# A change to a kernel

A Trainium2 kernel in raw Bass. Each change is traced through the code before it is run; then its result is given, and at the end why.

## The inputs

From the reference program:

~~~python
D_MODEL = 1024
BATCH = 1
SEQ = 1024
DEPTH = 1
CHUNK = 128
A_WIDTH = D_MODEL
A_GROUPS = 8
A_GROUP_DIM = A_WIDTH // A_GROUPS
N_HEADS = 16
HEAD_DIM = 64
B_WIDTH = N_HEADS * HEAD_DIM
DILATED_PATTERNS = ((128, 1), (512, 4), (2048, 16))
BLOCK = 128
N_BRANCHES = 2
EPS = 1e-6
NEG_INF = -1e30
IN_COLS = 3 * A_WIDTH + 4 * B_WIDTH + N_BRANCHES * D_MODEL
DEPTH_2 = 2
N_A = DEPTH_2 // 2
N_B = DEPTH_2 - N_A
EXPAND = 2
D_INNER = EXPAND * D_MODEL
SSM_HEAD_DIM = 64
SSM_HEADS = D_INNER // SSM_HEAD_DIM
N_GROUPS = 4
HEADS_PER_GROUP = SSM_HEADS // N_GROUPS
D_STATE = 128
CONV_K = 4
CONV_DIM = D_INNER + 2 * N_GROUPS * D_STATE
IN_PROJ_DIM = 2 * D_INNER + 2 * N_GROUPS * D_STATE + SSM_HEADS
DT_MIN = 0.001
DT_MAX = 0.1
SB_HEAD_DIM = 64
SB_HEADS = D_MODEL // SB_HEAD_DIM
SB_WIDTH = SB_HEADS * SB_HEAD_DIM
SB_BLOCK = 128
PLE_DIM = 256
NORM_EPS = 1e-6
_drawn_inputs = setup_inputs
def setup_inputs(seed=0):
    out = dict(first_inputs(seed))
    for name, value in second_inputs(seed + 1).items():
        if name != "x":
            out[name + "_2"] = value
    return out
def setup_inputs(seed=0):
    import zlib
    import numpy as np
    out = dict(_drawn_inputs(seed))
    spreads = {}
    factors = {'g_v': 6.271,
     'm_conv_b_2': 5.911,
     'kv_norm_2': 4.08,
     'k_norm_2': 8.0,
     's_norm_2': 4.242,
     'q_norm_2': 8.0,
     'ple_norm_2': 5.928}
    for name, (base, spread) in spreads.items():
        noise = np.random.default_rng([zlib.crc32(name.encode()), seed]).standard_normal(out[name].shape)
        drawn = base * np.exp(spread * noise) if base else spread * noise
        out[name] = __import__('jax').numpy.asarray(drawn.astype(out[name].dtype))
    for name, factor in factors.items():
        out[name] = (out[name] * factor).astype(out[name].dtype)
    return out
~~~

## The kernel

This version passes the check below. Parts that the changes do not touch are left out, as marked.

~~~python
from contextlib import ExitStack
import numpy as np
import concourse.bass as bass
from concourse import mybir
F32 = mybir.dt.float32
F32R = mybir.dt.float32r
ALU = mybir.AluOpType
ACT = mybir.ActivationFunctionType
P = 128
S = 1024
DM = 1024
KT = DM // P
NC = S // P
H = 512
EPS = 1e-6
HEADS = 16
HD = 64
PAIRS = HEADS // 2
NEG = -1e30
GROUPS = 4
GT = 4
# ... lines 22 to 38 left out
class Kernel:
    def __init__(self, nc, ctx, io):
        self.nc, self.io = nc, io
        self.taken = []
        def sb(name, shape, dt=F32):
            return ctx.enter_context(nc.sbuf_tensor(name, shape, dt))
        self.ones = sb("ones", [P, P])
        self.ident = sb("ident", [P, P])
        self.vec = sb("vec", [P, N_VEC])
        self.eps = sb("eps", [P, 1])
# ... lines 49 to 54 left out
        self.whi = sb("whi", [P, 2, 8, P], F32R)
        self.wlo = sb("wlo", [P, 2, 8, P], F32R)
        self.w_land = [ctx.enter_context(nc.semaphore(f"w_land{s}")) for s in range(2)]
        self.w_hi = ctx.enter_context(nc.semaphore("w_hi"))
        self.w_lo = ctx.enter_context(nc.semaphore("w_lo"))
    def semaphores(self, prefix):
        def sem(name):
            self.taken.append(self.nc.alloc_semaphore(prefix + name))
# ... lines 63 to 68 left out
    def gain(self, name, k):
        return self.vec[:, VEC[name] + k:VEC[name] + k + 1]
# ... lines 71 to 76 left out
        n0, count = FIRST[stage], STAGES[stage]
# ... lines 78 to 82 left out
    def split_hi(self, act, lap, s):
        act.wait_ge(self.w_land[s], 16 * lap + 16)
        act.activation(self.whi[:, s, :, :], self.wraw[:, s, :, :], ACT.Copy).then_inc(self.w_hi, 1)
    def split_lo(self, dve, lap, s):
        dve.wait_ge(self.w_hi, 2 * lap + (s + 1))
        dve.tensor_tensor(self.wlo[:, s, :, :], self.wraw[:, s, :, :],
                          self.whi[:, s, :, :].bitcast(F32), ALU.subtract).then_inc(self.w_lo, 1)
    def products(self, pe, out, s, w0, k, xhi, xlo, half, start, stop):
        cols = slice(half * H, half * H + H)
        pe.matmul(out, self.whi[:, s, w0, :], xhi[:, k, cols], start=start, stop=False)
        pe.matmul(out, self.whi[:, s, w0, :], xlo[:, k, cols], start=False, stop=False)
        return pe.matmul(out, self.wlo[:, s, w0, :], xhi[:, k, cols], start=False, stop=stop)
    def dense(self, pe, out, s, xhi, xlo, x_ready=None):
        for k in range(KT):
            if x_ready is not None:
                pe.wait_ge(x_ready, k + 1)
# ... lines 99 to 104 stand in the diff
            act.activation(xhi[:, k, :], src[:, k, :], ACT.Copy).then_inc(done, 1)
        else:
            act.activation(xhi[:, k, :], src[:, k, :], ACT.Copy, scale=self.gain(gain, k)).then_inc(done, 1)
    def tile_lo(self, dve, xlo, xhi, src, k, gain, hi_done, done):
        dve.wait_ge(hi_done, k + 1)
        high = xhi[:, k, :].bitcast(F32)
        if gain is None:
            dve.tensor_tensor(xlo[:, k, :], src[:, k, :], high, ALU.subtract).then_inc(done, 1)
        else:
            dve.scalar_tensor_tensor(xlo[:, k, :], src[:, k, :], self.gain(gain, k), high,
                                     ALU.mult, ALU.subtract).then_inc(done, 1)
# ... lines 116 to 147 left out
    def norm_root(self, act, sums, features, sums_done, root_done):
        act.wait_ge(sums_done, 1)
        act.activation(self.root[:, :], sums[:, 0:NC], ACT.Sqrt, scale=1.0 / features,
                       bias=self.eps[:, 0:1]).then_inc(root_done, 1)
# ... lines 152 to 165 left out
def stage_v(K, block, D, x_sb, xhi, xlo, vN):
    nc, n0 = K.nc, FIRST["v"]
    with ExitStack() as ctx:
        sem = K.semaphores("v_")
        turned = ctx.enter_context(nc.psum_tensor("v_turned", [P, S], F32))
        sums = ctx.enter_context(nc.psum_tensor("v_sums", [P, H], F32))
        scaled = ctx.enter_context(nc.sbuf_tensor("v_scaled", [P, 2, S], F32))
        x_hi, x_lo, sq_done, acc_done = sem("x_hi"), sem("x_lo"), sem("sq"), sem("acc")
        sums_done, root_done, rtok_done = sem("sums"), sem("root"), sem("rtok")
        spread_done, r_done = sem("spread"), sem("r")
        mm, evac, gelu, vsq, vacc = sem("mm"), sem("evac"), sem("gelu"), sem("vsq"), sem("vacc")
# ... lines 177 to 329 left out
def stage_ug(K, block, before, D, xhi, xlo, vN, yhi, ylo):
    nc, io, n0 = K.nc, K.io, FIRST["ug"]
    ends, steps = before
    with ExitStack() as ctx:
# ... lines 334 to 341 left out
        mm, u_scaled, g_scaled, u_gelu, g_silu = sem("mm"), sem("us"), sem("gs"), sem("gelu"), sem("silu")
        ws_land, bs_land, select_go = sem("ws_land"), sem("bs_land"), sem("select_go")
        wm_done, v_scaled, mix, biased, uy, y_done = sem("wm"), sem("vs"), sem("mix"), sem("biased"), sem("uy"), sem("y")
        y_hi, y_lo = sem("y_hi"), sem("y_lo")
# ... lines 346 to 441 left out
    nc, n0 = K.nc, FIRST["pa"]
# ... lines 443 to 445 left out
        mm, g_scaled, g_sig, m_done, spilled = sem("mm"), sem("gs"), sem("sig"), sem("merged"), sem("spilled")
# ... lines 447 to 502 left out
        return dict(mm=mm, g_scaled=g_scaled, spilled=spilled)
# ... lines 504 to 517 left out
def half_done_slot(c, half):
    return SLOT_OF[(2 * c + half) * KT + KT - 1]
def stage_attention(K, block, before, D, xhi, xlo, stack, out, y_first, gates):
    nc, io = K.nc, K.io
    name = "att"
    n0 = FIRST[name]
    TK, TQ, TV, TG = range(4)
    with ExitStack() as ctx:
        sem = K.semaphores(name + "_")
        sb = lambda n, shape: ctx.enter_context(nc.sbuf_tensor(f"{name}_{n}", shape, F32))
# ... lines 528 to 547 left out
        dn, evac = sem("dn"), sem("evac")
# ... lines 549 to 586 left out
        def _(pool):
# ... lines 588 to 606 left out
            def split(p, c):
                K.split_lo(pool, 2 * p + (n0 // 2 + c // 2), c % 2)
# ... lines 609 to 727 left out
        def _(act):
            def split(p, c):
                if not (isinstance(p, int) and p == 0 and c < 2):
                    act.wait_ge(dn, 8 * p + (2 * c - 2))
                K.split_hi(act, 2 * p + (n0 // 2 + c // 2), c % 2)
# ... lines 733 to 768 left out
            def pair(p, q, more):
                for slot in range(19):
# ... lines 771 to 784 left out
                    if more:
                        if slot == half_done_slot(TK, 1) + 1:
# ... lines 787 to 789 left out
                    if slot == half_done_slot(2, 1) + 1:
                        split(p + 2, 0)
                    if more and slot == 18:
                        high_v(p + 1, 1 - q, 0)
                if more:
                    high_v(p + 1, 1 - q, 1)
                part_y(p, 7)
            split(0, 2)
            high(0, 0, TK)
            split(0, 3)
            high(0, 0, TQ)
            split(1, 0)
            for g in range(2):
# ... lines 803 to 808 stand in the diff
                cols = slice(half * H, half * H + H)
                dve.wait_ge(dn, 8 * p + (2 * c + half + 1))
                if c == TK and not (p == 0):
# ... lines 812 to 815 left out
                if c == TQ and p < PAIRS:
# ... lines 817 to 820 left out
            def low_q(p, q, h):
                dve.wait_ge(q_hi, p + 1)
                rows_h = slice(HD * h, HD * h + HD)
                dve.tensor_tensor(stack[HD - HD * h:P - HD * h, q, h, :], qT[rows_h, :],
                                  stack[rows_h, q, h, :].bitcast(F32), ALU.subtract).then_inc(q_lo, 1)
# ... lines 826 to 836 left out
            def normalise(p, r):
                h, i = ROWS[r]
                dve.wait_ge(ex, 16 * p + (r + 1))
                dve.reciprocal(rinv[:, r:r + 1], rsum[:, r:r + 1]).then_inc(ri, 1)
                dve.wait_ge(ri, 16 * p + (r + 1))
                row = rows[:, ROW_AT[r]:ROW_AT[r] + (i + 1) * P]
                dve.tensor_scalar(row, row, rinv[:, r:r + 1], None, ALU.mult).then_inc(even, 1)
            def low_v(p, q, g):
                dve.wait_ge(v_hi, 2 * p + (g + 1))
                v = pV[:, :].rearrange("p (c d) -> p c d", d=P)
                dve.tensor_tensor(v0[:, 4 * g:4 * g + 4, HD:P], v[:, :, 0:HD],
                                  v0[:, 4 * g:4 * g + 4, 0:HD].bitcast(F32), ALU.subtract)
                dve.tensor_tensor(v1[:, q, 4 * g:4 * g + 4, 0:HD], v[:, :, HD:P],
                                  v1[:, q, 4 * g:4 * g + 4, HD:P].bitcast(F32), ALU.subtract).then_inc(v_lo, 1)
            def low_weights(p, u, g):
# ... lines 852 to 854 left out
                dve.tensor_tensor(w_low[:, n % 2, 0:cols], turned[n % 2][:, 0:cols],
                                  w_high[:, n % 2, 0:cols].bitcast(F32), ALU.subtract).then_inc(t_lo, 1)
            def add_y(p, u):
                h, j = u // 4, BLOCKS[u % 4]
                rows_h = slice(HD * h, HD * h + HD)
                dve.wait_ge(y_part, 8 * p + (u + 1))
                if u == 0:
                    dve.wait_ge(y_free, p + 1)
                dve.tensor_tensor(y_sb[rows_h, 2 * P * j:2 * P * j + 2 * P], pO[rows_h, 0:2 * P],
# ... lines 864 to 875 stand in the diff
                        for half in range(2):
                            if half_done_slot(c, half) + 1 == slot:
                                scale(p + 1, 1 - q, c, half)
                    if more:
# ... lines 880 to 882 left out
                    if more and slot == 18:
                        low_v(p + 1, 1 - q, 0)
                scale(p + 1, 1 - q, 3, 1)
                if more:
# ... lines 887 to 896 left out
                    for h in range(2):
                        low_q(0, 0, h)
            for g in range(2):
# ... lines 900 to 905 stand in the diff
    HALF = KT // 2
    with ExitStack() as ctx:
        sem = K.semaphores("pb_")
        D2, D3, D4 = (ctx.enter_context(nc.psum_tensor(f"pb_D{i}", [P, S], F32)) for i in (2, 3, 4))
        late = [t[:, :] for t in (D, D2, D3, D4)]
# ... lines 911 to 913 left out
        y_hi, y_lo, y_land = sem("y_hi"), sem("y_lo"), [sem(f"y_land{k}") for k in range(HALF)]
        mm, g_scaled, g_sig, prod, m_done, a_land = sem("mm"), sem("gs"), sem("sig"), sem("prod"), sem("merged"), sem("a_land")
# ... lines 916 to 933 left out
        def _(pe):
            def gate_tile(i):
                if i == 0:
                    pe.sem_inc(mm, 1)
                else:
                    pe.wait_ge(K.w_lo, 2 * i + (n0 + 1))
                    pe.wait_ge(g_scaled, i)
                    K.dense(pe, D[:, :], 0, xhi, xlo).then_inc(mm, 1)
            def early_tile(i):
# ... lines 943 to 949 stand in the diff
                    pe.wait_ge(g_scaled, HALF)
                if i == HALF + 1:
                    pe.wait_ge(prod, HALF)
                K.dense(pe, late[i - HALF], i % 2, yhi, ylo).then_inc(mm, 1)
# ... lines 954 to 959 left out
        def _(act):
            def early_tile(i):
                act.wait_ge(g_scaled, i + 1)
                act.activation(gate, gate, ACT.Sigmoid).then_inc(g_sig, 1)
                for s in range(2):
                    act.wait_ge(mm, 2 * i + s + 1)
                    K.split_hi(act, i + (n0 // 2 + 1), s)
            def late_tile(i):
                act.wait_ge(g_land[i % 2], 16 * ((i - HALF) // 2) + 16)
                act.activation(loaded_gate[i % 2], loaded_gate[i % 2], ACT.Sigmoid).then_inc(g_sig, 1)
                act.wait_ge(mm, HALF + i + 1)
                K.split_hi(act, n0 // 2 + HALF + (i - HALF) // 2 + 1, i % 2)
                for n in MERGED_PARTS[i]:
# ... lines 973 to 979 stand in the diff
                K.tile_hi(act, yhi, y, k, None, y_hi)
            for i in range(HALF):
# ... lines 982 to 985 left out
        def _(dve):
# ... lines 987 to 992 left out
            def early_tile(i):
# ... lines 994 to 996 left out
                K.split_lo(dve, i + (n0 // 2 + 1), 0)
                dve.wait_ge(mm, 2 * i + 2)
                merge_tile(i, gate, D2[:, :])
                K.split_lo(dve, i + (n0 // 2 + 1), 1)
            def late_tile(i):
                dve.wait_ge(mm, HALF + i + 1)
                merge_tile(i, loaded_gate[i % 2], late[i - HALF])
                K.split_lo(dve, n0 // 2 + HALF + (i - HALF) // 2 + 1, i % 2)
                for n in MERGED_PARTS[i]:
                    dve.wait_ge(o_hi, n + 1)
                    k = (HALF + n) % KT
# ... lines 1008 to 1014 stand in the diff
                early_tile(i)
            for i in range(HALF, KT):
                late_tile(i)
        return dict(mm=mm, prod=prod, o_lo=o_lo)
SH = 32
GH = SH // GROUPS
# ... lines 1021 to 1027 left out
class Decay:
    def __init__(self, nc, ctx, parts):
        sb = lambda n, shape, dt=F32: ctx.enter_context(nc.sbuf_tensor("decay_" + n, shape, dt))
        self.hi, self.lo, self.gain = parts
        self.tri, self.head, self.expA = sb("tri", [P, P]), sb("head", [P, 2, SH]), sb("expA", [P, SH])
def stage_out(K, block, before, f_sb, xhi, xlo, x_dram, decay):
    nc, io, n0, name = K.nc, K.io, FIRST["out"], "out"
    with ExitStack() as ctx:
        sem = K.semaphores(name + "_")
        D = ctx.enter_context(nc.psum_tensor(name + "_D", [P, 2, S], F32))
        raw = ctx.enter_context(nc.sbuf_tensor("decay_raw", [P, KT, SH], F32))
        mm, added = sem("mm"), sem("added")
        order = [(KT // 2 + i) % KT for i in range(KT)]
        sq_done, acc_done, landed, w_done = sem("sq"), sem("acc"), sem("landed"), sem("w_done")
# ... lines 1042 to 1050 left out
        def _(sp):
            sp.wait_ge(before["mm"], 3 * KT // 2)
            sp.dma_start(raw[:, :, :], io["w_dt"][:, :, :]).then_inc(landed, 16)
            sp.dma_start(decay.head[:, :, :], io["dt_head"][:, :].partition_broadcast(P)).then_inc(landed, 16)
            sp.dma_start(decay.tri[:, :], io["causal"][:, :]).then_inc(landed, 16)
# ... lines 1056 to 1068 left out
        def _(pe):
            for n in range(KT):
# ... lines 1071 to 1082 left out
                elif n < KT - 1:
                    K.dense(pe, D[:, n % 2, :], n % 2, xhi, xlo).then_inc(mm, 1)
# ... lines 1085 to 1111 left out
def stage_ssm(K, block, before, xhi, xlo, f_sb, decay, dt, dte, acum, e_acum, e_end, acum_dram):
    nc, io, n0 = K.nc, K.io, FIRST["ssm"]
    out_mm, out_added, out_acc, x_free, add_tile = before
    with ExitStack() as ctx:
        sem = K.semaphores("ssm_")
        sb = lambda n, shape, dt=F32: ctx.enter_context(nc.sbuf_tensor("ssm_" + n, shape, dt))
        D = ctx.enter_context(nc.psum_tensor("ssm_D", [P, S], F32))
# ... lines 1119 to 1131 left out
        yhi = sb("yhi", [P, GT, S], F32R)
# ... lines 1133 to 1141 left out
        ylo = sb("ylo", [P, GT, S], F32R)
# ... lines 1143 to 1149 left out
        dn, evac = sem("dn"), sem("evac")
# ... lines 1151 to 1156 left out
        silu, yz, y_hi, y_lo = sem("silu"), sem("yz"), sem("y_hi"), sem("y_lo")
# ... lines 1158 to 1161 left out
        x_hi, x_lo, dt_mm, copied, stored = sem("x_hi"), sem("x_lo"), sem("dt_mm"), sem("copied"), sem("stored")
# ... lines 1163 to 1357 left out
        def _(act):
            def split(g, m, outs):
                act.wait_ge(dn, OUTS * g + outs)
                K.split_hi(act, 7 * g + (n0 // 2 + m // 2), m % 2)
# ... lines 1362 to 1399 left out
            def group(g):
# ... lines 1401 to 1446 left out
                for k in range(GT - 1):
                    act.wait_ge(yz_early, 3 * g + (k + 1))
                    high_y(k, slice(0, Y_EARLY)).then_inc(y_hi_early, 1)
                for k in range(GT - 1):
                    act.wait_ge(yz, 4 * g + (k + 1))
                    high_y(k, slice(Y_EARLY, S)).then_inc(y_hi, 1)
# ... lines 1453 to 1456 left out
                high_y(GT - 1, slice(0, S)).then_inc(y_hi, 1)
                square_y(2)
                square_y(GT - 1)
# ... lines 1460 to 1466 stand in the diff
            for g in range(GROUPS):
                group(g)
        @block.vector
        def _(dve):
            def split(g, m):
                K.split_lo(dve, 7 * g + (n0 // 2 + m // 2), m % 2)
            def scale(g, o, dst, half):
                cols = slice(half * H, half * H + H)
                dve.wait_ge(dn, OUTS * g + (o + 1))
# ... lines 1476 to 1481 left out
            def start():
                for k in range(KT):
                    if k == KT - 1:
                        add_tile(dve, k)
                    dve.wait_ge(x_hi, k + 1)
                    dve.scalar_tensor_tensor(xlo[:, k, :], f_sb[:, k, :], decay.gain[:, k:k + 1],
                                             xhi[:, k, :].bitcast(F32), ALU.mult, ALU.subtract).then_inc(x_lo, 1)
# ... lines 1489 to 1583 left out
            def group(g):
# ... lines 1585 to 1611 left out
                for slot in range(10):
# ... lines 1613 to 1623 left out
                    if slot == 7:
                        dve.wait_ge(y_turned, 8 * g + 7)
                        for k in range(GT - 1):
                            gate_y(k, slice(0, Y_EARLY)).then_inc(yz_early, 1)
# ... lines 1628 to 1638 left out
                for k in range(GT - 1):
                    dve.wait_ge(y_hi, 4 * g + (k + 1))
                    low_y(k, late).then_inc(y_lo, 1)
# ... lines 1642 to 1644 left out
                gate_y(GT - 1, slice(0, S)).then_inc(yz, 1)
                split(g, 11)
                dve.wait_ge(y_hi, 4 * g + GT)
                low_y(GT - 1, slice(0, S)).then_inc(y_lo, 1)
# ... lines 1649 to 1660 left out
                for j in range(KT):
                    for half in range(2):
                        cols = slice(half * H, half * H + H)
                        dve.wait_ge(dn, OUTS * g + (20 + 2 * j + half + 1))
                        dve.tensor_tensor(tmp[:, cols], banks[2 * j + half], Rg[:, cols],
# ... lines 1666 to 1672 stand in the diff
            for q in (xd, y_done, y_turned):
                dve.sem_inc(q, 1)
            start()
            for g in range(GROUPS):
                group(g)
        @block.gpsimd
        def _(pool):
            def group(g):
                for c in range(STEPS):
# ... lines 1682 to 1686 left out
                    for b in ([0, 1] if c == 0 else [c + 1] if c + 1 < NC else []):
                        pool.wait_ge(row_land[b % 2], 64 * g + (16 * (b // 2) + 16))
                        pool.sem_inc(select_go, 1)
                        pool.affine_select(out=E[b % 2], in_=E[b % 2], compare_op=ALU.is_ge, fill=NEG, base=0,
# ... lines 1691 to 1696 stand in the diff
                q_parts=16, q_square=16, q_sum=17)
def stage_embed(K, block, xhi, xlo, f_sb, unused):
    nc, io, name = K.nc, K.io, "ple0"
    n0 = FIRST[name]
    KP = 2
    with ExitStack() as ctx:
        sem = K.semaphores(name + "_")
        sb = lambda n, shape, dt=F32: ctx.enter_context(nc.sbuf_tensor(f"{name}_{n}", shape, dt))
        D = ctx.enter_context(nc.psum_tensor(name + "_D", [P, 2, S], F32))
        pP = ctx.enter_context(nc.psum_tensor(name + "_pP", [P, 2, S], F32))
        p_raw, p_hi, p_lo = unused[:, 0:KP, :], sb("p_hi", [P, KP, S], F32R), sb("p_lo", [P, KP, S], F32R)
        w_raw = unused[:, KP:2 * KP, :].rearrange("p a (b m) -> p (a b) m", m=P)
        w_raw = w_raw.rearrange("p (j k) m -> p j k m", k=KP)
        w_hi, w_lo = sb("w_hi", [P, KT, KP, P], F32R), sb("w_lo", [P, KT, KP, P], F32R)
# ... lines 1711 to 1713 left out
        landed, parts, p_lows = sem("landed"), sem("parts"), sem("p_lows")
        mm, pm, scaled, sig, gated, added = sem("mm"), sem("pm"), sem("scaled"), sem("sig"), sem("gated"), sem("added")
        x_hi, x_lo, sq_done, acc_done = sem("x_hi"), sem("x_lo"), sem("sq"), sem("acc")
# ... lines 1717 to 1719 left out
        def sigmoid(act, n):
            s = n % 2
            act.wait_ge(scaled, n + 1)
            act.activation(gate[:, s, :], gate[:, s, :], ACT.Sigmoid).then_inc(sig, 1)
# ... lines 1724 to 1746 left out
        def _(sp):
            sp.dma_start(p_raw[:, :, :], io["pT"][0].rearrange("(k p) t -> p k t", p=P)).then_inc(landed, 16)
            sp.dma_start(w_raw[:, :, :, :], io["w_ple"][0].rearrange("j p k m -> p j k m")).then_inc(landed, 16)
            K.load_ahead(sp, name)
        @block.tensor
        def _(pe):
            def embed(j):
                s = j % 2
                if j >= 2:
                    pe.wait_ge(gated, j - 1)
                for k in range(KP):
                    for half in range(2):
                        cols = slice(half * H, half * H + H)
                        pe.matmul(pP[:, s, cols], w_hi[:, j, k, :], p_hi[:, k, cols], start=k == 0, stop=False)
                        pe.matmul(pP[:, s, cols], w_hi[:, j, k, :], p_lo[:, k, cols], start=False, stop=False)
                        last = pe.matmul(pP[:, s, cols], w_lo[:, j, k, :], p_hi[:, k, cols],
                                         start=False, stop=k == KP - 1)
                last.then_inc(pm, 1)
            for j in range(KT):
                s = j % 2
                if j == KT - 1:
                    embed(j)
# ... lines 1769 to 1784 stand in the diff
                    last = K.products(pe, D[:, 1, half * H:half * H + H], 1, k, k, xhi, xlo, half, k == 0, k == KT - 1)
                last.then_inc(x_free if k < KT - 1 else mm, 1)
        @block.scalar
# ... lines 1788 to 1802 stand in the diff
        @block.gpsimd
        def _(pool):
            for n in range(1, KT - 2):
                sum_square(pool, n)
        @block.vector
# ... lines 1808 to 1823 stand in the diff
        steps = dict(sigmoid=sigmoid, square=square, sum_square=sum_square, scale=scale, weigh=weigh)
        return ends, steps
def stage_stick(K, block, before, xhi, xlo, f_sb, f_dram, stack, out, embed):
# ... lines 1827 to 1829 left out
    n0 = FIRST[name]
    TK, TV, TQ, TG = range(4)
    with ExitStack() as ctx:
        sem = K.semaphores(name + "_")
        sb = lambda n, shape: ctx.enter_context(nc.sbuf_tensor(f"{name}_{n}", shape, F32))
        ps = lambda n, cols: ctx.enter_context(nc.psum_tensor(f"{name}_{n}", [P, cols], F32))
        D = ps("D", S)
# ... lines 1837 to 1850 left out
        keep = sb("keep", [P, 2, S + 1])
        rows = sb("rows", [P, ROW_COLS])
        k_root, k_inv = sb("k_root", [P, 16]), sb("k_inv", [P, 16])
# ... lines 1854 to 1859 stand in the diff
        kRaw, square, kN = K.sq[:, 0, :], K.sq[:, 1, :], K.sq[:, 1, :]
        dn, evac = sem("dn"), sem("evac")
        v_turn, v_hi, v_lo = sem("v_turn"), sem("v_hi"), sem("v_lo")
# ... lines 1863 to 1866 left out
        landed, masks, w_gain, recip = sem("landed"), sem("masks"), sem("w_gain"), sem("recip")
        turn, t_hi, t_lo, pv = sem("turn"), sem("t_hi"), sem("t_lo"), sem("pv")
        y_part, y_add, y_out, silu, gated = sem("y_part"), sem("y_add"), sem("y_out"), sem("silu"), sem("gated")
        x_hi, x_lo, sums_done, root_done = sem("x_hi"), sem("x_lo"), sem("sums"), sem("root")
# ... lines 1871 to 1881 left out
        def _(sp):
            sp.wait_ge(ends["added"], KT)
            sp.dma_start(select[:, :], io["select"][:, :]).then_inc(landed, 16)
# ... lines 1885 to 1895 left out
            sp.wait_ge(qk, 16 * (PAIRS - 1))
# ... lines 1897 to 1903 left out
            for j in range(KT):
                sp.wait_ge(e_copy, 2 * j + 2)
                sp.dma_start(embed[j, :, :], K.sq[:, j % 2, :]).then_inc(e_left[j % 2], 16)
                if j == KT - 3:
                    sp.wait_ge(qk, 16 * PAIRS)
# ... lines 1909 to 1913 left out
        def output_parts(act, k):
            if k < KT - 1:
                act.wait_ge(y_land[k], 16)
            else:
                act.wait_ge(y_out, PAIRS)
            if k == KT // 2:
                act.wait_ge(e_mm, 2 * KT)
            src = f_sb[:, k, :] if k < KT - 1 else y_sb[:, :]
            act.activation(xhi[:, k, :], src, ACT.Copy).then_inc(o_hi, 1)
        def output_low_parts(dve, k):
            src = f_sb[:, k, :] if k < KT - 1 else y_sb[:, :]
            dve.wait_ge(o_hi, k + 1)
            dve.tensor_tensor(xlo[:, k, :], src, xhi[:, k, :].bitcast(F32), ALU.subtract).then_inc(o_lo, 1)
        @block.tensor
        def _(pe):
# ... lines 1929 to 1955 left out
            def head_sums(p, which):
                pe.wait_ge(squared, 2 * p + (which + 1))
                if which == 1:
                    pe.wait_ge(v_lo, 2 * p + 2)
                elif not (p == 0):
                    pe.wait_ge(rooted, 2 * p)
                for c in range(NC):
                    last = pe.matmul(pV[:, 2 * c:2 * c + 2], square[:, c * P:c * P + P], select[:, :],
                                     start=True, stop=True)
                last.then_inc(summed, 1)
# ... lines 1966 to 2023 left out
            def embed_half(n):
                j, half = n // 2, n % 2
                if n == 0:
                    pe.wait_ge(e_low, 2)
                    pe.wait_ge(evac, 8 * PAIRS + 2)
# ... lines 2029 to 2037 left out
            def pair(p, q, more):
                u = 0
                for slot in range(19):
                    if slot < 16:
                        score(p, q, slot)
                    if not more:
                        for n in EMBED_HALVES.get(slot, ()):
                            embed_half(n)
                    if more:
                        units(p + 1, u, u + UNITS[slot])
# ... lines 2048 to 2056 stand in the diff
            pe.wait_ge(ends["scaled"], KT - 1)
            pe.wait_ge(K.w_lo, n0 + 1)
            for half in range(2):
# ... lines 2060 to 2072 left out
            pe.wait_ge(masks, 4)
# ... lines 2074 to 2077 left out
        def _(act):
            def split(p, c):
                if not (isinstance(p, int) and p == 0 and c < 2):
                    act.wait_ge(dn, 8 * p + (2 * c - 2))
                if not (isinstance(p, int) and p == PAIRS):
                    act.wait_ge(w_gain, 4 * p + (c + 1))
                K.split_hi(act, 2 * p + (n0 // 2 + c // 2), c % 2)
# ... lines 2085 to 2098 left out
            def root_of(p, which):
                act.wait_ge(summed, 2 * p + (which + 1))
                act.activation((q_root if which else k_root)[:, :], pV[:, 0:16], ACT.Sqrt, scale=1.0 / HD,
                               bias=K.eps[:, 0:1]).then_inc(rooted, 1)
# ... lines 2103 to 2120 left out
            AUX = dict(k_parts=lambda p, q: high(p, q, TK), q_parts=lambda p, q: high(p, q, TQ),
                       k_square=lambda p, q: square_of(p, q, 0), q_square=lambda p, q: square_of(p, q, 1),
                       k_sum=lambda p, q: root_of(p, 0), q_sum=lambda p, q: root_of(p, 1),
# ... lines 2124 to 2126 left out
            def gate(p, q):
                act.wait_ge(evac, 8 * p + 10)
                act.wait_ge(v_turn, 2 * p + 2)
                act.activation(K.acc[:, :], gT[:, q, :], ACT.Sigmoid).then_inc(silu, 1)
# ... lines 2131 to 2172 left out
            def pair(p, q, more):
                for slot in range(19):
# ... lines 2175 to 2180 left out
                    if slot == 1:
                        gate(p, q)
                        split(p + 1, 1)
                    if not more:
                        if slot in (2, 3):
                            act.wait_ge(e_land, 32)
                            act.wait_ge(dn, 8 * PAIRS)
# ... lines 2188 to 2200 stand in the diff
                        output_parts(act, k)
            act.sem_inc(sig, 1)
            act.wait_ge(ends["mm"], KT - 1)
            split(0, 0)
            for k in range(KT - 1):
                act.wait_ge(ends["x_free"], k + 1)
                K.tile_hi(act, xhi, f_sb, k, None, x_hi)
            steps["sigmoid"](act, KT - 1)
            act.wait_ge(ends["mm"], KT)
            split(0, 1)
            steps["square"](act, KT - 1)
            K.tile_hi(act, xhi, f_sb, KT - 1, None, x_hi)
            K.norm_root(act, pV, DM, sums_done, root_done)
            act.wait_ge(masks, 4)
# ... lines 2215 to 2220 left out
        def _(dve):
            def split(p, c):
                K.split_lo(dve, 2 * p + (n0 // 2 + c // 2), c % 2)
            def scale(p, q, c, half):
                cols = slice(half * H, half * H + H)
                dve.wait_ge(dn, 8 * p + (2 * c + half + 1))
# ... lines 2227 to 2233 left out
            def products(p, r):
# ... lines 2235 to 2238 left out
                dve.tensor_tensor_scan(k, k, first[:, S - n:S][:, ::-1], 0.0, ALU.mult, ALU.max).then_inc(scan, 1)
            def low_v(p, q, g):
# ... lines 2241 to 2244 left out
                dve.tensor_tensor(v1[:, q, 4 * g:4 * g + 4, 0:HD], v[:, :, HD:P],
                                  v1[:, q, 4 * g:4 * g + 4, HD:P].bitcast(F32), ALU.subtract).then_inc(v_lo, 1)
            def low_weights(p, u, g):
# ... lines 2248 to 2250 left out
                dve.tensor_tensor(w_low[:, n % 2, 0:cols], turned[n % 2][:, 0:cols],
                                  w_high[:, n % 2, 0:cols].bitcast(F32), ALU.subtract).then_inc(t_lo, 1)
# ... lines 2253 to 2264 left out
            def norm_k(p, g):
                dve.wait_ge(k_spread, 2 * p + (g + 1))
                k = kRaw[:, g * H:g * H + H]
                dve.scalar_tensor_tensor(k, k, gains[:, 0:1], pV[:, :], ALU.mult, ALU.mult).then_inc(k_done, 1)
# ... lines 2269 to 2274 left out
            def low_q(p, q, h):
                dve.wait_ge(q_hi, p + 1)
                rows_h = slice(HD * h, HD * h + HD)
                dve.tensor_tensor(stack[HD - HD * h:P - HD * h, q, h, :], qT[rows_h, :],
                                  stack[rows_h, q, h, :].bitcast(F32), ALU.subtract).then_inc(q_lo, 1)
# ... lines 2280 to 2293 left out
            def ahead(p, q, slot):
# ... lines 2295 to 2302 left out
                if slot == half_done_slot(1, 1) + 1:
                    split(p, 3)
                aux(p, q, slot)
            def pair(p, q, more):
                for slot in range(19):
# ... lines 2308 to 2313 left out
                    if not more and slot == 2:
                        split(p + 1, 1)
                    if not more and slot in (3, 4):
                        dve.wait_ge(e_high, slot - 2)
                        dve.tensor_tensor(e_lo[slot - 3], e_raw[slot - 3], e_hi[slot - 3].bitcast(F32),
# ... lines 2319 to 2329 stand in the diff
                        output_low_parts(dve, k)
            dve.sem_inc(evac, 2)
            dve.sem_inc(t_lo, 2)
            dve.sem_inc(y_add, 1)
            split(0, 0)
            for k in range(KT - 2):
                K.tile_lo(dve, xlo, xhi, f_sb, k, None, x_hi, x_lo)
            steps["scale"](dve, KT - 1)
            K.tile_lo(dve, xlo, xhi, f_sb, KT - 2, None, x_hi, x_lo)
            steps["weigh"](dve, KT - 1)
            split(0, 1)
            steps["sum_square"](dve, KT - 1)
# ... lines 2342 to 2354 stand in the diff
        @block.gpsimd
        def _(pool):
            def gain(p, c):
                n = (p + (n0 // 4)) * 2 + c // 2
                pool.wait_ge(K.w_land[c % 2], 16 * n + 16)
                g = K.vec[:, VEC["kv_norm"]:VEC["kv_norm"] + KT] if c in (TK, TV) else \
                    K.vec[:, VEC["s_norm"]:VEC["s_norm"] + KT]
                tile = K.wraw[:, c % 2, :, :]
                pool.tensor_tensor(tile, tile, g.unsqueeze(2).to_broadcast([P, KT, P]), ALU.mult).then_inc(w_gain, 1)
            def weigh(p, r):
# ... lines 2365 to 2369 left out
                pool.tensor_tensor(row, row,
                                   keep[:, r % 2, S - n + 1:S + 1], ALU.mult).then_inc(ex, 1)
# ... lines 2372 to 2377 left out
            def low_k(p, q):
# ... lines 2379 to 2381 left out
                for h in range(2):
                    rows_h = slice(HD * h, HD * h + HD)
                    pool.tensor_tensor(k_low[rows_h, h, :], kT[rows_h, :],
                                       stack[rows_h, q, 2 + h, :].bitcast(F32), ALU.subtract).then_inc(k_lo, 1)
# ... lines 2386 to 2423 left out
            pool.wait_ge(masks, 4)
# ... lines 2425 to 2450 left out
    nc, n0 = K.nc, FIRST["sout"]
    with ExitStack() as ctx:
        sem = K.semaphores("sout_")
        D = ctx.enter_context(nc.psum_tensor("sout_D", [P, 2, S], F32))
        mm, added, sq_done, acc_done, x_free = sem("mm"), sem("added"), sem("sq"), sem("acc"), sem("x_free")
# ... lines 2456 to 2515 left out
def stage_last(K, block, before, xhi, xlo, h, product, embed, out):
    nc, io, name = K.nc, K.io, "ple1"
    n0 = FIRST[name]
    ends, steps = before
    with ExitStack() as ctx:
        sem = K.semaphores(name + "_")
        D = ctx.enter_context(nc.psum_tensor(name + "_D", [P, 2, S], F32))
        spread = ctx.enter_context(nc.psum_tensor(name + "_spread", [P, S], F32))
        sums = ctx.enter_context(nc.psum_tensor(name + "_sums", [P, H], F32))
        gate = K.sq
        mm, scaled, sig, gated, added = sem("mm"), sem("scaled"), sem("sig"), sem("gated"), sem("added")
        x_hi, x_lo, sums_done, root_done = sem("x_hi"), sem("x_lo"), sem("sums"), sem("root")
# ... lines 2528 to 2601 left out
def bass_program(nc, io, out):
    with ExitStack() as ctx:
        K = Kernel(nc, ctx, io)
        def tensors(stack, *names, dt=F32):
            return [stack.enter_context(nc.sbuf_tensor(n, [P, KT, S], dt)) for n in names]
# ... lines 2607 to 2609 left out
        embed = nc.dram_tensor("embed", (KT, P, S), F32, kind="Internal").ap()
# ... lines 2611 to 2614 left out
        with ExitStack() as b1:
# ... lines 2616 to 2618 left out
            with ExitStack() as b2:
# ... lines 2620 to 2622 left out
                with nc.Block() as block:
                    with nc.psum_tensor("a_D", [P, 2, S], F32) as D:
# ... lines 2625 to 2627 left out
                        with ExitStack() as b3:
                            yhi, ylo = tensors(b3, "ya_hi", "ya_lo", dt=F32R)
# ... lines 2630 to 2634 left out
                with nc.Block() as block, ExitStack() as b3:
                    with bank, ExitStack() as b4:
                        yhi, ylo = tensors(b4, "yb_hi", "yb_lo", dt=F32R)
                        before = stage_pb(K, block, D, xhi, xlo, y_dram, y, yhi, ylo, branch_a, gates, y)
                    with ExitStack() as shared:
                        parts = [shared.enter_context(nc.sbuf_tensor("decay_" + n, [P, KT, SH], F32R)) for n in ("hi", "lo")]
                        parts.append(shared.enter_context(nc.sbuf_tensor("decay_gain", [P, KT], F32)))
# ... lines 2642 to 2648 left out
                with nc.Block() as block:
                    with nc.sbuf_tensor("ple_in", [P, 4, S], F32) as unused:
# ... lines 2651 to 2693 left out
    put("q_g", np.tile(a["q_norm_2"][0], 2))
    put("k_g", np.tile(a["k_norm_2"], 2))
# ... lines 2696 to 2714 left out
~~~

## The check

Each version is built for the chip and then run in the instruction-level simulator with its race detector on. The run must end, and the outputs must be finite and agree with the reference within bounds. A version can fail by a data race, a semaphore race, a deadlock, NaN or inf, wrong values, a read of memory that it has not written, or a refusal by the build. The simulator fills memory that was never written with NaN and refuses most reads of bytes that still belong to an earlier tile. The race detector takes semaphore waits and drains, with what follows from them, as order. Queue order serves between TensorE's matmuls and transposes, except in the row-tile case below; on another engine it does not order a compute instruction's write after an earlier compute instruction's read, whatever the distance. It also counts as data races, when nothing orders them, two engines on one PSUM bank and 32-partition quadrant, reads included; two matmuls from different row tiles of one tiling mode into one bank and quadrant; and two Pool instructions in which different Q7 cores both read or both write the same 16 partitions, the cores being counted from each operand's start partition. A wait on an engine's compute instruction covers its earlier compute instructions. Most reads of SBUF or PSUM bytes last written under another tensor's name are refused, padding included.

## Change 1, to the kernel above

~~~diff
--- before.py
+++ after.py
@@ -99,6 +99,18 @@
             for half in range(2):
                 last = self.products(pe, out[:, half * H:half * H + H], s, k, k, xhi, xlo, half,
                                      k == 0, k == KT - 1)
+        return last
+    def dense_by_parts(self, pe, out, s, xhi, xlo, hi_ready, lo_ready):
+        for k in range(KT):
+            pe.wait_ge(hi_ready, k + 1)
+            for half in range(2):
+                cols = slice(half * H, half * H + H)
+                pe.matmul(out[:, cols], self.whi[:, s, k, :], xhi[:, k, cols], start=k == 0, stop=False)
+                pe.matmul(out[:, cols], self.wlo[:, s, k, :], xhi[:, k, cols], start=False, stop=False)
+            pe.wait_ge(lo_ready, k + 1)
+            for half in range(2):
+                cols = slice(half * H, half * H + H)
+                last = pe.matmul(out[:, cols], self.whi[:, s, k, :], xlo[:, k, cols], start=False, stop=k == KT - 1)
         return last
     def tile_hi(self, act, xhi, src, k, gain, done):
         if gain is None:
@@ -803,6 +815,7 @@
                 high_v(0, 0, g)
             for p in range(PAIRS):
                 pair(p, p % 2, p < PAIRS - 1)
+            split(PAIRS + 1, 1)
         @block.vector
         def _(dve):
             def scale(p, q, c, half):
@@ -864,12 +877,14 @@
                                   part[rows_h, :], ALU.add).then_inc(y_add, 1)
             def pair(p, q, more):
                 for slot in range(19):
-                    if 1 <= slot <= 16:
+                    if 1 <= slot < 16:
                         normalise(p, slot - 1)
                     if slot in range(5, 19, 2):
                         add_y(p, slot // 2 - 2)
                     for unit, g in turns_of(slot - 1):
                         low_weights(p, unit, g)
+                    if slot == 16:
+                        normalise(p, 15)
                     if slot < 16:
                         add_bias(p, slot)
                     for c in range(4):
@@ -900,6 +915,8 @@
                 low_v(0, 0, g)
             for p in range(PAIRS):
                 pair(p, p % 2, p < PAIRS - 1)
+            dve.wait_ge(dn, 8 * (PAIRS + 1) + 1)
+            K.split_lo(dve, 2 * (PAIRS + 1) + n0 // 2, 1)
 MERGED_PARTS = {4: (0, 1, 2), 5: (3, 4), 6: (5,), 7: (6, 7)}
 def stage_pb(K, block, D, xhi, xlo, y_dram, y, yhi, ylo, spill, gates, merged):
     nc, n0 = K.nc, FIRST["pb"] + 4
@@ -943,7 +960,10 @@
                 pe.wait_ge(K.w_lo, 2 * i + (n0 + 2))
                 if i >= 1:
                     pe.wait_ge(prod, i)
-                K.dense(pe, D2[:, :], 1, yhi, ylo, y_lo if i == 0 else None).then_inc(mm, 1)
+                if i == 0:
+                    K.dense_by_parts(pe, D2[:, :], 1, yhi, ylo, y_hi, y_lo).then_inc(mm, 1)
+                else:
+                    K.dense(pe, D2[:, :], 1, yhi, ylo).then_inc(mm, 1)
             def late_tile(i):
                 pe.wait_ge(K.w_lo, n0 + HALF + i + 1)
                 if i == HALF:
@@ -973,7 +993,6 @@
                     act.wait_ge(m_done, n + 2)
                     k = (HALF + n) % KT
                     act.activation(xhi[:, k, :], merged[:, k, :], ACT.Copy).then_inc(o_hi, 1)
-            K.split_hi(act, n0 // 2, 1)
             for k in range(KT):
                 if k >= HALF:
                     act.wait_ge(y_land[k - HALF], 16)
@@ -1008,7 +1027,6 @@
                     dve.tensor_tensor(xlo[:, k, :], merged[:, k, :], xhi[:, k, :].bitcast(F32),
                                       ALU.subtract).then_inc(o_lo, 1)
             dve.sem_inc(m_done, 1)
-            K.split_lo(dve, n0 // 2, 1)
             for k in range(KT):
                 K.tile_lo(dve, ylo, yhi, y, k, None, y_hi, y_lo)
             for i in range(HALF):
@@ -1460,7 +1478,7 @@
                 act.wait_ge(sums_done, g + 1)
                 act.activation(K.root[:, :], pCB[:, 0:NC], ACT.Sqrt, scale=1.0 / GC,
                                bias=K.eps[:, 0:1]).then_inc(root_done, 1)
-                for m in range(4):
+                for m in range(4 if g < GROUPS - 1 else 3):
                     split(g, 12 + m, 24 + 4 * m)
             act.sem_inc(cb_copy, 1)
             start()
@@ -1666,7 +1684,7 @@
                                           ALU.mult).then_inc(evac, 1)
                         dve.wait_ge(evac, OUTS * g + (20 + 2 * j + half + 3))
                         dve.tensor_tensor(f_sb[:, j, cols], f_sb[:, j, cols], tmp[:, cols], ALU.add).then_inc(scaled, 1)
-                    if j % 2 == 1:
+                    if j % 2 == 1 and not (g == GROUPS - 1 and j == KT - 1):
                         split(g, 12 + j // 2)
                     dve.wait_ge(scaled, 16 * g + (2 * j + 2))
             dve.sem_inc(evac, 2)
@@ -1691,6 +1709,7 @@
                                            pattern=[[0, GH], [1, P]], channel_multiplier=-1).then_inc(sel, 1)
             for g in range(GROUPS):
                 group(g)
+PARTS_SLOT = 11
 EMBED_HALVES = {4: (0,), 5: (1,), 6: (2,), 7: (3,), 8: (4,), 9: (5,), 10: (6,), 11: (7,), 12: (8,), 13: (9,),
             14: (10,), 15: (11,), 16: (12,), 17: (13,), 18: (14, 15)}
 AUX_SLOT = dict(k_square=5, k_sum=6, k_wide=8, k_spread0=9, k_spread1=10, v_turn0=12, v_turn1=13, k_parts=11, k_low=17,
@@ -1769,16 +1788,18 @@
                 pe.wait_ge(K.w_lo, n0 + j + 1)
                 if j >= 2:
                     pe.wait_ge(scaled, j - 1)
-                if j < KT - 1:
-                    K.dense(pe, D[:, s, :], s, xhi, xlo, x_lo if j == 0 else None).then_inc(mm, 1)
                 if j == 0:
-                    pe.wait_ge(p_lows, 2)
+                    K.dense_by_parts(pe, D[:, s, :], s, xhi, xlo, x_hi, x_lo).then_inc(mm, 1)
+                elif j < KT - 1:
+                    K.dense(pe, D[:, s, :], s, xhi, xlo).then_inc(mm, 1)
                 if j == 1:
                     pe.wait_ge(acc_done, KT)
                     K.norm_sums(pe, sums, sums_done)
+                    pe.wait_ge(p_lows, 2)
+                    embed(0)
                     K.norm_spread(pe, spread, rtok_done, 1, spread_done)
                     pe.wait_ge(r_done, 1)
-                if j < KT - 1:
+                if 0 < j < KT - 1:
                     embed(j)
             for k in range(KT):
                 for half in range(2):
@@ -1788,15 +1809,18 @@
         def _(act):
             for k in range(KT):
                 K.tile_hi(act, xhi, f_sb, k, name, x_hi)
+            K.split_hi(act, n0 // 2, 1)
             act.wait_ge(landed, 32)
             act.activation(p_hi[:, :, :], p_raw[:, :, :], ACT.Copy).then_inc(parts, 1)
             act.activation(w_hi[:, :, :, :], w_raw[:, :, :, :], ACT.Copy).then_inc(parts, 1)
             for k in range(KT):
                 K.square(act, f_sb[:, k, :], k, sq_done, acc_done)
+            act.wait_ge(mm, 1)
+            K.split_hi(act, n0 // 2 + 1, 0)
             K.norm_root(act, sums, DM, sums_done, root_done)
             for n in range(KT - 1):
                 sigmoid(act, n)
-                if n < KT - 2:
+                if 0 < n < KT - 2:
                     act.wait_ge(mm, n + 1)
                     K.split_hi(act, n // 2 + (n0 // 2 + 1), n % 2)
                 square(act, n)
@@ -1808,16 +1832,19 @@
         def _(dve):
             for k in range(KT):
                 K.tile_lo(dve, xlo, xhi, f_sb, k, name, x_hi, x_lo)
+            K.split_lo(dve, n0 // 2, 1)
+            dve.wait_ge(parts, 1)
+            dve.tensor_tensor(p_lo[:, :, :], p_raw[:, :, :], p_hi[:, :, :].bitcast(F32), ALU.subtract).then_inc(p_lows, 1)
             dve.wait_ge(parts, 2)
-            dve.tensor_tensor(p_lo[:, :, :], p_raw[:, :, :], p_hi[:, :, :].bitcast(F32), ALU.subtract).then_inc(p_lows, 1)
             dve.tensor_tensor(w_lo[:, :, :, :], w_raw[:, :, :, :], w_hi[:, :, :, :].bitcast(F32),
                               ALU.subtract).then_inc(p_lows, 1)
             K.sum_squares(dve, KT, sq_done, acc_done)
+            K.split_lo(dve, n0 // 2 + 1, 0)
             K.norm_recip(dve, root_done, rtok_done)
             K.norm_copy(dve, spread, spread_done, r_done)
             for n in range(KT - 1):
                 scale(dve, n)
-                if n < KT - 2:
+                if 0 < n < KT - 2:
                     K.split_lo(dve, n // 2 + (n0 // 2 + 1), n % 2)
                 weigh(dve, n)
         ends = dict(mm=mm, pm=pm, scaled=scaled, gated=gated, added=added, acc=new_acc, x_free=x_free)
@@ -1854,6 +1881,7 @@
         q_root, q_inv = sb("q_root", [P, 16]), sb("q_inv", [P, 16])
         q_pos, q_neg = sb("q_pos", [P, 2, 16]), sb("q_neg", [P, 2, 16])
         gains = sb("gains", [P, 1])
+        spare = sb("spare", [P, PAIRS])
         select = sb("select", [P, 2])
         first = sb("first", [P, S])
         kT = K.sq[:, 0, :]
@@ -2048,9 +2076,11 @@
                         u += UNITS[slot]
                     for unit, g in turns_of(slot - 1):
                         values(p, q, unit, g)
+                    if more and slot == AUX_SLOT["k_sum"]:
+                        head_sums(p + 1, 0)
                     for unit, g in turns_of(slot):
                         turn_weights(p, unit, g)
-                    if more:
+                    if more and slot != AUX_SLOT["k_sum"]:
                         aux(p + 1, slot)
             pe.sem_inc(pv, 2)
             pe.sem_inc(turn, 4)
@@ -2188,13 +2218,15 @@
                             act.activation(e_hi[slot - 2], e_raw[slot - 2], ACT.Copy).then_inc(e_high, 1)
                         for n in EMBED_HALVES.get(slot - 1, ()):
                             embed_copy(n)
+                        if PARTS_SLOT <= slot < PARTS_SLOT + KT // 2:
+                            output_parts(act, slot - PARTS_SLOT)
                     if more:
                         ahead(p + 1, 1 - q, slot)
-                if not more:
+                if more:
+                    act.activation(spare[:, p:p + 1], K.eps[:, 0:1], ACT.Sigmoid)
+                else:
                     for n in EMBED_HALVES[18]:
                         embed_copy(n)
-                    for k in range(KT // 2):
-                        output_parts(act, k)
                 part_y(p, 7)
                 if not more:
                     for k in range(KT // 2, KT):
@@ -2319,11 +2351,10 @@
                                           ALU.subtract).then_inc(e_low, 1)
                     if more:
                         ahead(p + 1, 1 - q, slot)
+                    elif PARTS_SLOT < slot <= PARTS_SLOT + KT // 2:
+                        output_low_parts(dve, slot - PARTS_SLOT - 1)
                 if more:
                     scale(p + 1, 1 - q, 3, 1)
-                else:
-                    for k in range(KT // 2):
-                        output_low_parts(dve, k)
                 add_y(p, 7)
                 if not more:
                     for k in range(KT // 2, KT):
@@ -2342,13 +2373,14 @@
             K.tile_lo(dve, xlo, xhi, f_sb, KT - 1, None, x_hi, x_lo)
             K.norm_recip(dve, root_done, rtok_done)
             K.norm_copy(dve, scores, spread_done, r_done)
-            dve.wait_ge(landed, 16)
-            dve.memset(first[:, 0:S - P], 0.0).then_inc(masks, 1)
-            dve.tensor_copy(first[:, S - P:S], K.ident[:, :]).then_inc(masks, 1)
-            dve.memset(keep[:, :, S:S + 1], 0.0).then_inc(masks, 1)
-            dve.tensor_tensor(gains[:, :], K.gain("q_g", 0), K.gain("k_g", 0), ALU.mult).then_inc(masks, 1)
             for slot in range(19):
                 ahead(0, 0, slot)
+                if slot == half_done_slot(0, 0) + 1:
+                    dve.wait_ge(landed, 16)
+                    dve.memset(first[:, 0:S - P], 0.0).then_inc(masks, 1)
+                    dve.tensor_copy(first[:, S - P:S], K.ident[:, :]).then_inc(masks, 1)
+                    dve.memset(keep[:, :, S:S + 1], 0.0).then_inc(masks, 1)
+                    dve.tensor_tensor(gains[:, :], K.gain("q_g", 0), K.gain("k_g", 0), ALU.mult).then_inc(masks, 1)
             scale(0, 0, 3, 1)
             for p in range(PAIRS):
                 pair(p, p % 2, p < PAIRS - 1)
~~~

### Trace

1. Hunks in order.
- `dense_by_parts`: per k, whi and wlo times xhi after `hi_ready`, then whi times xlo after `lo_ready`.
- Attention ACT: adds `split(PAIRS + 1, 1)`. This touches whi slot 1 and w_hi.
- Attention DVE: `normalise(p, 15)` moves behind `low_weights` at slot 16. A `split_lo` is added behind `dn >= 73`.
- stage_pb: early tile 0 uses the new routine, and both starting splits go.
- stage_ssm: the last group drops split m=15 on both engines.
- `PARTS_SLOT = 11`.
- stage_embed PE: tile 0 by parts, and `embed(0)` moves between norm_sums and norm_spread.
- stage_embed ACT and DVE: they take tile 1's split and bring tile 2's split forward, and DVE waits `parts` in two steps.
- stage_stick: `spare` [P,8], head_sums before turn_weights at slot 6, output parts 0..3 moved into slots 11..15, and masks moved into the ahead loop.

2. `dense_by_parts` arithmetic. For k=0 each half opens with `start=k == 0`. The halves are 512 fp32 columns, so each has its own bank and neither start clears the other's bits. For k=3 there are three adding products per half. For k=7 the last is `stop=k == KT - 1`. The products are the same three as in `products`. The returned matmul is the last one issued, and the Trainium skill's tensor engine page says that matmuls complete in program order, so `.then_inc` on it covers both halves.

3. pb weights. Tile numbering: attention's split(p, c) has lap `2 * p + (n0 // 2 + c // 2)`. Split(9,1) is therefore attention tile 37, slot 1. The removed pb call used lap n0//2 with n0 = FIRST["pb"]+4, slot 1. Attention already split (9,0) in `split(p + 2, 0)` at p=7, and pb skips gate tile 0's product with `pe.sem_inc(mm, 1)`, so tile 36 is pb's n0 and tile 37 is n0+1. One inc leaves and one comes, on both w_hi and w_lo, so `2 * i + (n0 + 2)` at i=0 still holds.

4. Is slot 1 free at that time? ACT waits dn >= 8*9+2-2 = 72, which is 36 tiles of two halves, so tile 35 has been consumed. DVE's `split_lo` waits w_hi, which follows that.

5. Can dn reach 73? Scales run to dn 72 through `scale(p + 1, 1 - q, 3, 1)` at p=7. A 73rd count has to come from gate tile 0, which pb does not compute and which must therefore have been produced in attention. Its inc line is left out. The wait has a purpose: Pool makes the other w_lo incs (`K.split_lo(pool, ...)`), and gate tile 0 cannot run before Pool's inc for it, so the DVE inc is ordered behind. The load of tile 37 is left out also. Nothing printed contradicts either.

6. Attention slot 16. Could low_weights for turns_of(15) need row 15, which now comes after it? add_y takes units 0..6 at slots 5,7,..,17, and unit 7 after the loop. There are two rows to a unit. Unit 6 covers rows 12 and 13, normalised at slots 13 and 14, and its sum is taken at 17. By that spacing unit 7's turns start at slot 16. turns_of itself is left out. For slots 1..15 the order is as before, and ri and even still count rows in order.

7. pb early tile 0: PE waits y_hi k+1 from `tile_hi` and y_lo k+1 from `tile_lo`. Neither producer needs mm before its eight tiles, so no cycle forms. wlo slot 1 is complete by the w_lo wait.

8. ssm to embed. ssm steps 7 laps per group, so m=14 and 15 of the last group are embed tiles 0 and 1. ACT runs `range(... else 3)`, giving m=12..14. DVE skips only j=7, which is m=15. Embed adds lap n0//2, slot 1, on both. bass_program opens a fresh Block for embed, so slot 1's old readers are done. PE j=0 needs only n0+1; j=1 needs n0+2, which DVE gives after its eight tile_lo.

9. Embed tile 2. ACT: `act.wait_ge(mm, 1)` then lap n0//2+1, slot 0. mm 1 comes from tile 0, whose waits are x_hi and x_lo only. DVE follows through w_hi and then goes to norm_recip, while root_done needs sums_done from PE j=1, which needs w_lo n0+2, already given. The loops now run n=1..5, tiles 3..7: none missing, none double. At n=1 the wait mm 2 frees slot 1.

10. Embed PSUM. D is 2x1024 fp32, four banks, and pP is four more, so all eight are taken and sums and spread must alias them. Does the moved `embed(0)` overwrite them? Before the change `embed(0)` wrote pP[:, 0] ahead of norm_sums and its result had to survive, while `embed(1)` waited r_done. D held tiles 0 and 1. So the norm scratch is in pP[:, 1]. `embed(0)` writes other banks, so ACT's root read beside it does not collide. `embed(1)` stays behind `r_done`.

11. `parts`: ACT alone increments it, p_hi first and w_hi second. Wait 1 covers p_hi, and the DMA through ACT's landed 32. PE's `p_lows` 2 now stands before `embed(0)`.

12. stick head_sums. AUX_SLOT names only k_sum for slot 6, so skipping aux there loses nothing else. It waits squared 2(p+1)+1, made by ACT at slot 5, and rooted 2(p+1), made in the previous round. Neither needs turn_weights of slot 6. The pV reuse wait is inside head_sums itself.

13. `spare`: K.eps is already read as a bias, and p=0..6 write one column each, with no reader. It adds 32 bytes per partition; the space total cannot be formed.

14. Output parts at ACT slots 11..14. Are the old xhi[:, 0:4] bytes still read? Pair 7's last dense is dn 64, and ACT waited `dn, 8 * PAIRS` at slot 2. The embedding operands sit elsewhere: the guard `act.wait_ge(e_mm, 2 * KT)` comes only at k=4, and k<4 never had it. y_land[0..3] belongs to early pairs, with k=7 taken straight from y_sb; the issuing lines are left out. Could they come after e_copy 12? That would stall slot 11, but no printed line puts them there.

15. DVE slots 12..15 wait o_hi k+1 from ACT one slot earlier. xlo's readers are covered through the same dn wait. o_hi and o_lo keep order k=0..7.

16. Masks. DVE now does part of ahead(0,0) first, up to the scale of half 0, which needs dn 1. PE stops at `pe.wait_ge(masks, 4)`. Does dn 1 precede that? Before it stands a `for half in range(2)` behind w_lo n0+1, tile 0's product. Its inc is in the omitted lines, but the first tile is likely done ahead of the masks wait. ACT's splits of tiles 0 and 1 also precede its masks wait, and their Pool gains must too. The next splits come at later slots. All masks waiters still get four incs.

17. Weighing. Step 10 rests on survival of results, and step 14 on dn 64. The open points are dn 73, y_land's place and dn 1 before masks; each would be a deadlock, and each reads as intended. The riskiest new access is the early write of xhi[:, 0:4] in the last pair, closed by `act.wait_ge(dn, 8 * PAIRS)`. A pass is expected, with a hang as the second choice.

Verdict before the run: it passes the check (chance of passing: 77 in 100).

### Result

The version passed the check. It also gave the right result on a Trainium2 chip.

## Why change 1 passed

A near version failed with a semaphore race:

~~~text
SemaphoreRace: DVE (I-9126) increments semaphore 103:w_lo from 77 to 78 and is not ordered after PE (I-6153)'s wait for it >= 77, which can be met by Pool (I-1876) (incremented it to 77) and also by this update: on hardware the wait may pass after either.
~~~

From that version to this one:

~~~diff
--- before.py
+++ after.py
@@ -916,4 +916,5 @@
             for p in range(PAIRS):
                 pair(p, p % 2, p < PAIRS - 1)
+            dve.wait_ge(dn, 8 * (PAIRS + 1) + 1)
             K.split_lo(dve, 2 * (PAIRS + 1) + n0 // 2, 1)
 MERGED_PARTS = {4: (0, 1, 2), 5: (3, 4), 6: (5,), 7: (6, 7)}
~~~

The delicate place is the hand-over of one weight tile from stage_pb to the end of attention. The two weight tiles that follow dn 72 are split by different engines: Pool splits the first, stage_pb's gate tile 0, through `K.split_lo(pool, ...)`, and DVE now splits the second, which stage_pb multiplies with `yhi` and `ylo`, with `K.split_lo(dve, 2 * (PAIRS + 1) + n0 // 2, 1)`. Both increment `w_lo`.

PE's wait for the first tile asks for `w_lo` >= 77, the count that Pool's increment reaches. DVE's increment must therefore be ordered after that wait or after Pool's increment. The added line `dve.wait_ge(dn, 8 * (PAIRS + 1) + 1)` asks for dn 73. Attention's own scales stop at 72, so count 73 belongs to the first half of that gate tile's product, which PE issues only after its wait on `w_lo`.

The near version lacks only this line. Its message gives the pair: DVE's step of `w_lo` from 77 to 78 is not ordered after PE's wait for 77, which Pool's increment was meant to meet. The rule comes from the message: a wait must not be satisfiable by a different, unordered increment. The removed pb splits balance the added ones, so `2 * i + (n0 + 2)` still counts right.

The trace in hindsight. The forecast was right. Step 5 decided it: it named Pool's and DVE's increments of `w_lo` and put DVE's behind gate tile 0 through dn 73. That is exactly the pair in the near version's message. Steps 3 and 4 recount correctly: tiles 36 and 37, dn 72 for 36 tiles. One slip changes nothing: step 9 says that embed tile 0 waits for x_hi and x_lo only, but `pe.wait_ge(K.w_lo, n0 + j + 1)` stands before it, and stage_ssm's kept split m=14 already gives that count.

Step 5 (the inc that makes dn 73), step 6 (`turns_of`), step 10 (where sums and spread lie), step 14 (the `y_land` issue) and step 16 (the first dn inc) rested on left-out lines. The pass settles the three open doubts about a hang: dn 73, `y_land` and dn 1 before masks. Step 17 ranked the early `xhi` write as riskiest; the near version's failure points to step 5 instead.

To carry over. When a split is moved so that two engines increment one semaphore in turn, check that the later engine's increment waits on something that follows every consumer's wait for the earlier count, or follows the increments which that wait counts, not just that the totals agree.
